# A change to a kernel

A Trainium2 kernel in raw Bass. Each change is traced through the code before it is run; then its result is given, and at the end why.

## The inputs

From the reference program:

~~~python
D_MODEL = 2048
BATCH = 1
SEQ = 256
DEPTH = 2
N_A_LAYERS = DEPTH // 2
N_B_LAYERS = DEPTH - N_A_LAYERS
MEM_LEN = 256
MEM_HEADS = 4
MEM_HEAD_DIM = 128
MEM_WIDTH = MEM_HEADS * MEM_HEAD_DIM
MIX_WIDTH = D_MODEL
POOL_WIDTH = MIX_WIDTH - MEM_WIDTH
POOL_WINDOWS = (2, 4, 8, 16)
N_POOL_GROUPS = len(POOL_WINDOWS)
POOL_GROUP = POOL_WIDTH // N_POOL_GROUPS
DIFF_HEAD_DIM = 64
DIFF_V_DIM = 2 * DIFF_HEAD_DIM
DIFF_HEADS = POOL_WIDTH // DIFF_V_DIM
DIFF_QK_WIDTH = DIFF_HEADS * DIFF_HEAD_DIM
DIFF_V_WIDTH = DIFF_HEADS * DIFF_V_DIM
KV_WIDTH = 2 * DIFF_QK_WIDTH + DIFF_V_WIDTH
ROPE_THETA = 500000.0
ROPE_DIM = DIFF_HEAD_DIM // 4
D_FF = 4 * D_MODEL
Q_BLOCK = 128
EPS = 1e-6
NEG_INF = -1e30
DEPTH_2 = 1
LRU_WIDTH = D_MODEL
LRU_BLOCKS = 16
LRU_BLOCK_DIM = LRU_WIDTH // LRU_BLOCKS
LRU_C = 8.0
CONV_WIDTH = 4
CONV_LEFT = 2
N_HEADS = 16
N_KV_HEADS = 4
HEAD_DIM = 128
GROUP = N_HEADS // N_KV_HEADS
ATTN_WIDTH = N_HEADS * HEAD_DIM
KV_WIDTH_2 = N_KV_HEADS * HEAD_DIM
def setup_inputs(seed=0):
    out = dict(first_inputs(seed))
    for name, value in second_inputs(seed + 1).items():
        if name != "x":
            out[name + "_2"] = value
    return out
def setup_inputs(seed=0):
    import zlib
    import numpy as np
    out = dict(_drawn_inputs(seed))
    spreads = {}
    factors = {'mix_norm': 5.922,
     'mem_norm': 8.0,
     'mem_q_norm': 8.0,
     'mem_k_norm': 8.0,
     'ffn_norm': 3.266,
     'kv_norm': 6.663,
     'k_norm': 8.0,
     'q_norm': 8.0,
     'subln_norm': 63.282,
     'norm_pre_w_2': 10.231,
     'conv_b_2': 16.898,
     'lru_b_r_2': 64.0,
     'lru_b_i_2': 64.0,
     'attn_sink_2': 200.0,
     'norm_post_w_2': 106.059}
    for name, (base, spread) in spreads.items():
        noise = np.random.default_rng([zlib.crc32(name.encode()), seed]).standard_normal(out[name].shape)
        drawn = base * np.exp(spread * noise) if base else spread * noise
        out[name] = __import__('jax').numpy.asarray(drawn.astype(out[name].dtype))
    for name, factor in factors.items():
        out[name] = (out[name] * factor).astype(out[name].dtype)
    return out
~~~

## The kernel

This version passes the check below. Parts that the changes do not touch are left out, as marked.

~~~python
import itertools
import math
from contextlib import ExitStack
import numpy as np
import concourse.bass as bass
from concourse import mybir
P = 128
TOK = 256
TB = TOK // P
D = 2048
NK = D // P
GW = 512
SLAB_K = 2
NSLAB = NK // SLAB_K
SLAB = SLAB_K * GW
RAW = 4
# ... lines 17 to 25 left out
QKW = DH * DK
# ... lines 27 to 38 left out
                  ("mem1", NK), ("pre", NK), ("mq0", 1), ("mq1", 1), ("mk0", 1), ("mk1", 1), ("subln", 1),
                  ("pscale", POOLW // P), ("convw", 4 * LB), ("convb", LB), ("br", 2 * LB), ("bi", 2 * LB),
                  ("lam", 2 * LB)):
    PCOL[_name] = _at
    _at += _n
# ... lines 44 to 49 stand in the diff
NCON = CR2 + 2 * TB * ROPE2
class N:
    def __init__(self, base, coef=0, reg=None):
        self.base, self.coef, self.reg = base, coef, reg
    def __mul__(self, k):
# ... lines 55 to 64 left out
def at(n):
    v = n.v if isinstance(n, N) else n
    assert not isinstance(v, int) or v > 0
    return v
class Group:
    def __init__(self, w, row, col, src, order=None, pieces=None, fold=None):
        self.w, self.row, self.col, self.src, self.fold = w, row, col, src, fold
# ... lines 72 to 74 left out
class Schedule:
# ... lines 76 to 85 left out
        self.info = {}
# ... lines 87 to 91 left out
    def at(self, eng, slab, name, *args):
        self.steps[eng].setdefault(slab, []).append((name, args))
    def weave(self, a, b, first):
        order = [(a, k) for k in first[0]] + [(b, k) for k in first[0]]
        for part in first[1:]:
            order += [(a, k) for k in part] + [(b, k) for k in part]
        assert len(order) == 2 * NSLAB
        for i, (g, k) in enumerate(order):
# ... lines 100 to 108 left out
    def epilogue(self, g, kind, *args, late=False):
        s = self.end(g)
        self.at("act", s + (2 if late else 1), "epi_" + kind, g, *args)
        self.at("dve", s + (3 if late else 1), "epi_" + kind, g, *args)
    def tail(self, slab_pe, slab_split, source, dst, kt, gain=None, lent=None):
# ... lines 114 to 121 left out
    def turned(self, slab_turn, slab_split, source, dst, kt, gain=None, room="u0"):
# ... lines 123 to 130 left out
    def attention(self, j, p):
        for name, off in (("in", 0), ("score", 1), ("pt", 5), ("pv", 6), ("ot", 7)):
            self.at("pe", p + off, "att_" + name, j)
        for name, off in (("qk", 3), ("exp", 4), ("pt", 8), ("hi", 10)):
# ... lines 135 to 137 left out
    def roomy(self, j, p):
        for name, off in (("in", 0), ("score", 1), ("pt", 5), ("pv", 7), ("ot", 9)):
            self.at("pe", p + off, "att_" + name, j)
        for name, off in (("qk", 3), ("exp", 5), ("pt", 8), ("hi", 11)):
# ... lines 142 to 144 left out
    def pair(self, i, p, score, pt):
        for name, at in (("in", p), ("score", score), ("pt", pt)):
            self.at("pe", at, "dif_" + name, i)
        for name, at, *a in (("qk", p + 3), ("exp", score + 4, 0), ("exp", score + 5, 1), ("pt", pt + 3)):
            self.at("act", at, "dif_" + name, i, *a)
        for name, at, a in (("smx", score + 3, 0), ("smx", score + 4, 1), ("prob", score + 5, 0),
                            ("prob", score + 6, 1)):
# ... lines 152 to 169 left out
def plan():
    sc = Schedule()
    S = NSLAB
# ... lines 173 to 188 left out
    sc.groups[q].need[0] = [("tail_lo", sc.tails - 1)]
# ... lines 190 to 215 left out
    def project_out(layer, src, dst, rst_ffn, first_order=None, need=(), woven=None):
# ... lines 217 to 231 left out
    def ffn(layer, rst, a, z, next_rst, next_gain):
        first = sc.group(f"w_ff1{layer}", 0, 0, a)
        sc.fed_late(first)
        sc.loops[first + 1] = dict(layer=layer, tail0=sc.tails, staged0=sc.staged, turn0=sc.turns, rst=rst, a=a, z=z)
        for _ in range(8 * (NCHUNK - 1)):
# ... lines 237 to 268 left out
        return sc.group(w, 0, col, 0, pieces=pieces, fold=fold)
# ... lines 270 to 282 left out
    sc.info.update(mem=(g0, m0), v=(v0, v1, v2), pv=(None, v1, None))
# ... lines 284 to 295 left out
    sc.epilogue(m1, "memv")
# ... lines 297 to 333 left out
    for i, g in enumerate(qs):
        sc.epilogue(g, "store", "u", 5, GW * i, late=True)
# ... lines 336 to 338 left out
    sc.epilogue(k, "store", "k2", 5, 0, late=True)
    sc.epilogue(v, "store", "v2", 5, 0, late=True)
# ... lines 341 to 343 left out
    for i, g in enumerate(ga):
        sc.epilogue(g, "silu", sc.halves, sc.tails, i, 0, late=True)
# ... lines 346 to 349 left out
    for i, g in enumerate(ul):
        sc.epilogue(g, "stage", sc.tails, late=True)
        sc.turned(S * (g + 1) + 4, S * (g + 1) + 12, ("out", g), "ut", 4 * i, room="x")
    gl = [sc.group("w_in_2", 0, D + GW * i, 0) for i in range(4)]
    for i, g in enumerate(gl):
        sc.epilogue(g, "silu", sc.halves, sc.tails, 4, 0, late=True)
# ... lines 356 to 364 left out
    for i, g in enumerate(ml):
        sc.epilogue(g, "sigm", sc.halves, sc.tails, 4, i, late=True)
# ... lines 367 to 380 left out
    for i in range(4):
# ... lines 382 to 388 left out
        sc.epilogue(a, "proj_a", i)
        sc.epilogue(b, "proj_b", sc.tails)
        if i < 3:
            sc.turned(S * (b + 1) + 1, S * (b + 2) + 1, ("out", b), 0, 4 * i, room="kv")
        else:
            sc.tail(S * (b + 1) + 3, S * (b + 1) + 5, ("out", b), 0, 4 * i)
    sc.at("pool", S * (b + 1) + 1, "x_back", a)
    for i in range(4):
        g = sc.group("w_out_2", 0, GW * i, 0)
# ... lines 398 to 404 stand in the diff
    ALU, ACT, AX = mybir.AluOpType, mybir.ActivationFunctionType, mybir.AxisListType
    sc = plan()
    S = NSLAB
    GALL = len(sc.groups)
    ctx = ExitStack()
    with ctx:
        place = {}
        def sb(name, cols, dt=f32):
            at = nc.sbuf_base
            place[name] = (at, at + 4 * cols)
            return ctx.enter_context(nc.sbuf_tensor(name, [P, cols], dt))
        def sem(name):
            return ctx.enter_context(nc.semaphore(name))
        raw = sb("raw", RAW * SLAB)
        whi, wlo = sb("whi", RAW * SLAB, f32r), sb("wlo", RAW * SLAB, f32r)
        sets = [(sb("set0_hi", NK * TOK, f32r), sb("set0_lo", NK * TOK, f32r)),
# ... lines 421 to 426 left out
        qk = sb("qk", 4 * TOK)
# ... lines 428 to 438 left out
        sets.append(tuple(nc.alloc_sbuf_tensor_at(n, [P, NK * TOK], f32r, offset=at[0])
# ... lines 440 to 453 left out
        gpost = u[:, 0:D]
# ... lines 455 to 465 left out
        fin_ss, fin_rs = small[:, 120:128], small[:, 128:130]
        lruc = sb("lruc", 4 * 2 * LB)
        xhs = ob
        acc = [ctx.enter_context(nc.psum_tensor(f"acc{i}", [P, TB * GW], f32)) for i in range(2)]
# ... lines 470 to 476 left out
        def pair_t(i):
            if i in (0, 2, 4):
                return two(stage_b, 2 * TOK)
            return two(qk, 2 * TOK) if i == 1 else tokens(u, POOLW, GW, D)
        def quad_bank(i):
            lent = sc.info["pv"][i]
            return tp if lent is None else acc[lent % 2]
        pair_score, pair_prob = (tp, sd), (prob, prob_b)
        def tail_bank(lent):
# ... lines 486 to 489 left out
            return tp if lent is None else acc[lent % 2]
# ... lines 491 to 501 left out
        ld = [sem(f"slab_loaded{i}") for i in range(RAW)]
        w_hi, w_lo, mm = sem("w_hi"), sem("w_lo"), sem("slab_multiplied")
        out_of = [sem("group_out0"), sem("group_out1")]
        names = ("tail_tp", "tail_hi", "tail_lo", "shuffled", "staged", "x_stat", "rstd_ok", "stage_th",
                 "att_in", "att_qk", "att_score", "att_smx", "att_exp", "att_prob", "att_pt", "att_ptc",
                 "att_pv", "att_o", "att_ot", "att_hi", "att_lo", "dif_in", "dif_qk", "dif_score",
                 "dif_smx", "dif_exp", "dif_prob", "dif_pt", "dif_ptc", "dif_pv", "dif_o",
                 "norm_square", "norm_sum", "rope_gain", "hgain_in",
                 "mk_norm", "mk_tp", "mk_t", "mq_norm", "q_norm", "k_norm", "rope",
# ... lines 511 to 517 stand in the diff
                 "x_out", "x_again", "ga_out", "ga_in", "mg_out", "mg_in", "lw0_in", "lw1_in", "post_in",
                 "out_done")
        sm = {n: sem(n) for n in names}
        block = ctx.enter_context(nc.Block())
        W = {}
        for i in range(2):
            for n in ("w_in", "w_out", "w_mem_kv", "w_ff1", "w_ff2"):
                W[f"{n}{i}"] = A[n][i]
# ... lines 526 to 531 stand in the diff
            return t[:, 0:TB * width].rearrange("p (b n) -> p b n", b=TB)[:, :, lo:lo + n]
        def two(t, n=GW):
            return t[:, 0:TB * n].rearrange("p (b n) -> p b n", b=TB)
        def gout(g):
            g = g if isinstance(g, N) else N(g)
            return out_of[g.base % 2], at(g.half() + 1)
        def headwise(kind, i):
# ... lines 539 to 551 left out
            return [kv[:, 2 * POOLW * b + 2 * QKW + GW * i:2 * POOLW * b + 2 * QKW + GW * (i + 1)]
                    .rearrange("p (h d) -> p h d", d=DV) for b in range(TB)], DV, None, sm["sub_ok"]
# ... lines 554 to 561 left out
        def loads(g, s):
            per = S // RAW
            pieces = [i for i, info in enumerate(sc.groups) if info.pieces]
            more = per * len([i for i in pieces if i < g.base])
            if g.base in pieces:
                more += s // RAW + 1
            return g * per + (s // RAW + 1 + more * (SLAB_K - 1))
        def segments():
            g = 0
            while g < GALL:
# ... lines 572 to 585 left out
        def source_ready(eng, src):
            kind = src[0]
            if kind == "mem":
                eng.wait_ge(sm[f"mem{src[1]}_in"], 16)
            elif kind == "mem1":
                eng.wait_ge(sm["mem2b_in" if src[1] % 2 else "mem2a_in"], at(16 * (src[1] // 2 + 1)))
            elif kind == "sub":
                eng.wait_ge(sm["sub_ok"], at(src[1] + 1))
            elif kind == "x0":
                eng.wait_ge(sm["x_in"], 16)
            elif kind == "x":
                s, n = gout(src[2])
                eng.wait_ge(s, n)
            elif kind == "out":
                s, n = gout(src[1])
                eng.wait_ge(s, n)
            elif kind == "staged":
                eng.wait_ge(sm["staged"], at(src[1] + 1))
        def source_rows(src, b):
            kind = src[0]
            if kind == "mem1":
                return mkv[:, TB * GW * (src[1] % 2) + GW * b:][:, 0:GW]
            if kind == "sub":
                return kv[:, 2 * POOLW * b + 2 * QKW + GW * src[1]:][:, 0:GW]
            if kind == "mem":
                return mem[:, D * b + GW * src[1]:][:, 0:GW]
            if kind in ("x", "x0", "x1"):
                return x[:, D * b + GW * src[1]:][:, 0:GW]
            return stage_b[:, GW * b:GW * (b + 1)]
        def source_tile(src, j, b):
            return source_rows(src, b)[:, P * j:P * (j + 1)]
        @block.sync
        def _(sp):
            def slab(g, s, w, row, col, k, pieces=None):
                n = g * S + s
                if n.base >= RAW:
                    sp.wait_ge(w_lo, at(n + (1 - RAW)))
                k = k * SLAB_K * P
                rows = (row + k).v
                dst = raw[:, (s % RAW) * SLAB:(s % RAW + 1) * SLAB]
                if isinstance(rows, int):
                    src = w[rows:rows + SLAB_K * P, :]
                else:
                    src = w[bass.ds(rows, SLAB_K * P), :]
                if pieces:
                    src = src[:, 0:2 * QKW].rearrange("(t p) (m c) -> p t m c", p=P, m=2)
                    dst = dst.rearrange("p (t m c) -> p t m c", t=SLAB_K, m=2)
                    for k in range(SLAB_K):
                        sp.dma_start(dst[:, k], src[:, k, :, col.base:col.base + GW // 2])\
                            .then_inc(ld[s % RAW], 16)
                else:
                    c = col.v
                    src = src[:, c:c + GW] if isinstance(c, int) else src[:, bass.ds(c, GW)]
                    sp.dma_start(dst.rearrange("p (t n) -> p t n", t=SLAB_K),
                                 src.rearrange("(t p) n -> p t n", p=P)).then_inc(ld[s % RAW], 16)
            def memory(i):
                sp.dma_start(tokens(mem, GW * i, GW, D),
                             A["mem"][0].rearrange("(b p) n -> p b n", p=P)[:, :, GW * i:GW * (i + 1)])\
                    .then_inc(sm[f"mem{i}_in"], 16)
            for kind, g, info in segments():
                if kind == "group":
                    for s in range(S):
                        if g == 0 and s < D // GW:
                            memory(s)
                        of, k, _, _ = sc.slab_of(g, s)
                        of = sc.groups[of]
                        slab(N(g), s, W[of.w], N(of.row), N(of.col), k, of.pieces)
                else:
                    with sp.Fori(0, NCHUNK - 1) as c:
                        cc = N(0, 1, c)
                        for k, (w, r, col, _) in enumerate(loop_groups(info, cc)):
# ... lines 657 to 667 stand in the diff
            pool.wait_ge(sm["mem3_in"], 16)
            dma(x[:].rearrange("p (b n) -> p b n", b=TB),
                A["x"][0].rearrange("(b p) n -> p b n", p=P)).then_inc(sm["x_in"], 16)
            for w, at_ in enumerate((RQN, RKN)):
                for half in range(2):
# ... lines 673 to 696 left out
            def gate_store(i, g):
                pool.wait_ge(*gout(g))
# ... lines 699 to 705 left out
            def merge_store(i, g):
                pool.wait_ge(*gout(g))
                dma(mg_dram[:, 2 * GW * i:2 * GW * (i + 1)], stage_b[:]).then_inc(sm["mg_out"], 16)
            def merge_load(i, a):
# ... lines 710 to 712 left out
                else:
                    s, n = gout(a - 1)
# ... lines 715 to 718 left out
            def lru_w(n):
# ... lines 720 to 722 left out
                for k, w in enumerate(("lru_w_r_2", "lru_w_i_2")):
                    dma(dst[:, :, k, :], A[w][0, :, n].rearrange("d i j -> i d j"))\
                        .then_inc(sm[f"lw{n % 2}_in"], 16)
            def x_back(a):
                pool.wait_ge(mm, at(S * (a + 1)))
                pool.wait_ge(sm["x_out"], 16)
                dma(x[:], x_dram).then_inc(sm["x_again"], 16)
                dma(gpost, A["post"]).then_inc(sm["post_in"], 16)
# ... lines 731 to 743 left out
            for g, info in list(sc.loops.items()) + [(GALL + 1, None)]:
# ... lines 745 to 751 left out
        def _(act):
            A_ = nc.scalar.activation
            chain = [0]
            def link(ins):
                chain[0] += 1
                ins.then_inc(sm["act_step"], 1)
                act.wait_ge(sm["act_step"], chain[0])
            def hi(g, s, fold=None):
                n = g * S + s
                act.wait_ge(ld[s % RAW], at(loads(g, s) * 16))
                if n.base >= RAW:
                    act.wait_ge(mm, at(n + (1 - RAW)))
                c = slice((s % RAW) * SLAB, (s % RAW + 1) * SLAB)
                if fold is None:
                    A_(whi[:, c], raw[:, c], ACT.Copy).then_inc(w_hi, 1)
                    return
                for t, c in rows_of(s):
                    ins = A_(whi[:, c], raw[:, c], ACT.Copy, scale=gain_of(fold, SLAB_K * s + t))
                ins.then_inc(w_hi, 1)
            def acc_of(g):
                g = g if isinstance(g, N) else N(g)
                act.wait_ge(mm, at(sc.end(g.base) if g.reg is None else g * S + S))
# ... lines 774 to 815 left out
            def epi_tanh(g, n, tails, stored, merged):
                act.wait_ge(sm["rstd_ok"], 6)
                act.wait_ge(*gout(g - 1))
                a, _ = acc_of(g)
# ... lines 820 to 823 left out
            def epi_last(g, i):
                a, _ = acc_of(g)
                for b in range(TB):
                    ins = A_(qk[:, GW * b:GW * (b + 1)], a[:, GW * b:GW * (b + 1)], ACT.Square,
                             accum_out=fin_ss[:, 4 * b + i:4 * b + i + 1])
                ins.then_inc(sm["ysq_ok"], 1)
# ... lines 830 to 844 left out
            def norm_square(kind, i, g, n):
                if g is None:
                    act.wait_ge(sm["dif_o"], i + 1)
                else:
                    act.wait_ge(*gout(g))
                if n:
                    act.wait_ge(sm["norm_sum"], n)
                views, d, _, _ = headwise(kind, i)
# ... lines 853 to 903 left out
            def att_exp(j):
                act.wait_ge(sm["att_smx"], at(j + 1))
                _, nmx, den, _ = stats[0]
                if j < B2J:
                    for r in range(4):
                        ins = A_(prob[:, TOK * r:TOK * (r + 1)], sd[:, TOK * r:TOK * (r + 1)], ACT.Exp,
                                 bias=nmx[:, r:r + 1], scale=query_scales(j)[:, r // 2, r % 2:r % 2 + 1],
                                 accum_out=den[:, r:r + 1])
# ... lines 912 to 918 left out
            def att_pt(j):
                act.wait_ge(sm["att_pt"], at(j + 1))
                A_(qk[:], sd[:], ACT.Copy).then_inc(sm["att_ptc"], 1)
            def dif_qk(i):
# ... lines 923 to 925 left out
                for m in range(2):
                    c = slice(2 * TOK * m, 2 * TOK * (m + 1))
                    ins = A_(qk[:, c], sd[:, c], ACT.Copy, scale=hgain[:, m:m + 1])
                ins.then_inc(sm["dif_qk"], 1)
            def dif_exp(i, hh):
                act.wait_ge(sm["dif_smx"], 2 * i + hh + 1)
                _, nmx, den, _ = stats[hh]
                for r in range(4):
                    pr = causal(pair_prob[hh], r)
                    ins = A_(pr, pr, ACT.Exp, bias=nmx[:, r:r + 1], scale=pair_scales(i, hh)[:, r // 2, r % 2:r % 2 + 1],
                             accum_out=den[:, r:r + 1])
                ins.then_inc(sm["dif_exp"], 1)
            def dif_pt(i):
                act.wait_ge(sm["dif_pt"], i + 1)
                A_(pair_t(i)[:, :, 0:3 * P], two(tp, 2 * TOK)[:, :, 0:3 * P], ACT.Copy).then_inc(sm["dif_ptc"], 1)
            def dif_out(i):
                act.wait_ge(sm["dif_pv"], i + 1)
                o = tokens(kv, 2 * QKW + GW * i, GW, 2 * POOLW)
                A_(o.rearrange("p b (h d) -> p h b d", d=DV),
# ... lines 945 to 947 left out
            def att_hi(j):
                act.wait_ge(sm["att_ot"], at(j + 1))
                kt = att_dst(j)
                A_(sets[1][0][:, TOK * kt:TOK * (kt + 2)], sd[:, 0:2 * TOK], ACT.Copy).then_inc(sm["att_hi"], 1)
            def pool_mid(i):
                act.wait_ge(sm["pool_mix"], at(i + 1))
                A_(qk[:, 0:PGT * TOK], sd[:, 0:PGT * TOK], ACT.Copy).then_inc(sm["pool_mid"], 1)
            def pool_hi(i):
                act.wait_ge(sm["pool_mm"], at(i + 1))
                for t in range(PGT):
                    kt = PGT * i + t
                    c = PCOL["pscale"] + kt
                    ins = A_(sets[1][0][:, TOK * kt:TOK * (kt + 1)], sd[:, TOK * t:TOK * (t + 1)], ACT.Copy,
                             scale=par[:, c:c + 1])
                ins.then_inc(sm["pool_hi"], 1)
            def gates(n):
# ... lines 964 to 967 left out
                for d in range(2):
                    for k in range(2):
                        c = (2 + k) * 2 * LB + LB * d + n
                        o = (2 * k + d) * TOK
                        ins = A_(prob[:, o:o + TOK], sd[:, (2 * d + k) * TOK:(2 * d + k + 1) * TOK],
                                 ACT.Tanh, bias=lruc[:, c:c + 1], scale=0.5)
                link(ins)
                for d in range(2):
                    th = prob[:, d * TOK:(d + 1) * TOK]
                    c, m = LB * d + n, 2 * LB + LB * d + n
                    A_(qk[:, d * TOK:(d + 1) * TOK], th, ACT.Exp,
                       bias=lruc[:, m:m + 1], scale=lruc[:, m:m + 1])
                    ins = A_(qk[:, (2 + d) * TOK:(3 + d) * TOK], th, ACT.Tanh,
                             bias=lruc[:, c:c + 1], scale=lruc[:, c:c + 1])
                ins.then_inc(sm["gates_ok"], 1)
            def root(n):
                act.wait_ge(sm["lru_sq"], n + 1)
                A_(addend, addend, ACT.Sqrt, scale=0.25).then_inc(sm["lru_root"], 1)
            def lru_hi(n):
                act.wait_ge(sm["lru_ok"], at(n + 1))
                A_(sets[2][0][:, TOK * n:TOK * (n + 1)], scan[:, 0:TOK], ACT.Copy).then_inc(sm["lru_hi"], 1)
            def lambda_exps():
                act.wait_ge(sm["lamx_ok"], 1)
                A_(lamv[:, 2:4], lamv[:, 0:2], ACT.Exp).then_inc(sm["lame_ok"], 1)
                A_(lruc[:, 6 * LB:8 * LB], lruc[:, 0:2 * LB], ACT.Exp, scale=-1.0).then_inc(sm["lexp_ok"], 1)
# ... lines 993 to 1010 left out
            for kind, g, info in segments():
# ... lines 1012 to 1015 left out
                else:
                    with act.Fori(0, NCHUNK - 1) as c:
                        cc = N(0, 1, c)
                        for k in range(8):
                            for s in range(S):
# ... lines 1021 to 1023 left out
                                if s == 1 and 1 <= k < 4:
                                    n = cc * 3 + (info["turn0"] + k - 1)
                                    tail(cc * 4 + (info["tail0"] + k - 1), info["z"], 4 * (k - 1), None, ("turned", n, "u0"))
                                if s == 1 and k < 4:
                                    epi_relu2(cc * 8 + (g + k - 1), info["rst"], q, t)
# ... lines 1029 to 1034 stand in the diff
            chain = [0]
            def link(ins):
                chain[0] += 1
                ins.then_inc(sm["dve_step"], 1)
                dve.wait_ge(sm["dve_step"], chain[0])
            def lo(g, s, fold=None):
                dve.wait_ge(w_hi, at(g * S + (s + 1)))
                if fold is not None:
                    for t, c in rows_of(s):
                        ins = V.scalar_tensor_tensor(out=wlo[:, c], in0=raw[:, c], scalar=gain_of(fold, SLAB_K * s + t),
                                                     in1=whi[:, c].bitcast(f32), op0=ALU.mult, op1=ALU.subtract)
                    ins.then_inc(w_lo, 1)
                    return
                c = slice((s % RAW) * SLAB, (s % RAW + 1) * SLAB)
                V.tensor_tensor(wlo[:, c], raw[:, c], whi[:, c].bitcast(f32), ALU.subtract).then_inc(w_lo, 1)
            def acc_of(g):
                g = g if isinstance(g, N) else N(g)
                dve.wait_ge(mm, at(sc.end(g.base) if g.reg is None else g * S + S))
                return acc[g.base % 2], out_of[g.base % 2]
            def rms(dst, ssq, n, count):
                v, h = small[:, 130:130 + count], small[:, 146:146 + count]
                i32 = mybir.dt.int32
                link(V.tensor_scalar(v, ssq, 1.0 / n, EPS, ALU.mult, ALU.add))
                link(V.tensor_scalar(h.bitcast(i32), v.bitcast(i32), 1, None, ALU.logical_shift_right))
                link(V.tensor_scalar(dst.bitcast(i32), h.bitcast(i32), -1.0, float(0x5F3759DF), ALU.mult,
                                     ALU.add))
                for k in range(3):
                    link(V.tensor_tensor(h, dst, v, ALU.mult))
                    link(V.scalar_tensor_tensor(out=h, in0=h, scalar=-0.5, in1=dst, op0=ALU.mult, op1=ALU.mult))
                    ins = V.scalar_tensor_tensor(out=dst, in0=h, scalar=1.5, in1=dst, op0=ALU.add, op1=ALU.mult)
                    if k < 2:
                        link(ins)
                return ins
            def epi_add(g, col):
                a, done = acc_of(g)
                xs = tokens(x, col, GW, D)
                V.tensor_tensor(xs, two(a), xs, ALU.add).then_inc(done, 1)
            def epi_relu2(g, k, q, tails):
                dve.wait_ge(*gout(g))
# ... lines 1074 to 1081 left out
            def epi_silu(g, n, tails, stored, merged):
# ... lines 1083 to 1085 left out
                link(V.tensor_scalar(stage_a[:], stage_a[:], 1.0, None, ALU.add))
                for b in range(TB):
                    c = slice(GW * b, GW * (b + 1))
# ... lines 1089 to 1091 left out
            def epi_sigm(g, n, tails, stored, merged):
                dve.wait_ge(sm["stage_th"], at(n + 1))
                stage_b_free(tails, stored, merged)
                V.tensor_scalar(stage_b[:], stage_a[:], 0.5, 0.5, ALU.mult, ALU.add).then_inc(out_of[g % 2], 1)
# ... lines 1096 to 1099 left out
            def epi_proj_b(g, tails):
# ... lines 1101 to 1103 left out
                V.tensor_tensor(stage_b[:], stage_b[:], stage_a[:], ALU.add).then_inc(done, 1)
            def x_rstd(k):
                dve.wait_ge(sm["x_stat"], at(4 * (k + 1)))
                link(V.tensor_reduce(rstd[k], sumsq[k].rearrange("p (b n) -> p b n", b=TB), AX.X, ALU.add))
                if k == 5:
                    link(rms(rstd[k], rstd[k], D, TB))
                    V.tensor_scalar(half_rstd, rstd[k], 0.5, None, ALU.mult).then_inc(sm["rstd_ok"], 1)
                else:
                    rms(rstd[k], rstd[k], D, TB).then_inc(sm["rstd_ok"], 1)
            def tail(t, dst, kt, gain, lent=None):
# ... lines 1114 to 1134 left out
                h, l = sets[dst]
# ... lines 1136 to 1165 left out
            def norm_sum(kind, i, g, n):
                _, d, _, _ = headwise(kind, i)
# ... lines 1168 to 1171 left out
            def norm_root(kind, i, g, n):
                _, d, _, told = headwise(kind, i)
# ... lines 1174 to 1190 left out
            def norm_rope(kind, i, g, n):
                views, _, table, told = headwise(kind, i)
# ... lines 1193 to 1225 left out
            def rope2(where, i, g):
                dve.wait_ge(*gout(g))
# ... lines 1228 to 1234 left out
            def att_smx(j):
# ... lines 1236 to 1238 left out
                mx, nmx, _, _ = stats[0]
# ... lines 1240 to 1262 left out
            def att_prob(j):
                dve.wait_ge(sm["att_exp"], at(j + 1))
                _, _, den, rden = stats[0]
# ... lines 1266 to 1268 left out
            def dif_smx(i, hh):
# ... lines 1270 to 1274 left out
                mx, nmx, _, _ = stats[hh]
# ... lines 1276 to 1287 left out
            def dif_prob(i, hh):
                dve.wait_ge(sm["dif_exp"], 2 * i + hh + 1)
                _, _, den, rden = stats[hh]
# ... lines 1291 to 1336 left out
            def lru_const():
                pad = ut.rearrange("p (n t) -> p n t", t=UTW)
                V.memset(pad[:, :, 0:2], 0.0)
                V.memset(pad[:, :, UTW - 1:UTW], 0.0).then_inc(sm["ut_pad"], 1)
            def conv(n):
                dve.wait_ge(sm["tail_hi"], at(sc.info["ut"] + n // 4 + 1))
                dve.wait_ge(sm["tail_lo"], sc.info["ut"] + n // 4 + 1)
                dve.wait_ge(sm["ut_pad"], 1)
# ... lines 1345 to 1382 left out
            def lru_lo(n):
                dve.wait_ge(sm["lru_hi"], at(n + 1))
                h, l = sets[2]
                c = slice(TOK * n, TOK * (n + 1))
                V.tensor_tensor(l[:, c], scan[:, 0:TOK], h[:, c].bitcast(f32), ALU.subtract)\
                    .then_inc(sm["lru_lo"], 1)
            def lambda_sums():
# ... lines 1390 to 1397 left out
                V.tensor_reduce(lamv[:, 0:2], ob[:, 0:2 * DK].rearrange("p (n d) -> p n d", d=DK), AX.X, ALU.add)
# ... lines 1399 to 1403 left out
                V.tensor_tensor(lruc[:, 0:w], lruc[:, 0:w], lam, ALU.max).then_inc(sm["lamx_ok"], 1)
            def lambda_done():
                dve.wait_ge(sm["lame_ok"], 1)
                link(V.tensor_tensor(lamv[:, 2:3], lamv[:, 3:4], lamv[:, 2:3], ALU.subtract))
                link(V.tensor_scalar(lamv[:, 2:3], lamv[:, 2:3], -LAM_INIT, None, ALU.add))
            def softplus(part):
# ... lines 1410 to 1412 left out
                if part == 0:
                    dve.wait_ge(sm["lexp_ok"], 1)
                    link(V.tensor_scalar(s, e, 2.0, None, ALU.add))
# ... lines 1416 to 1418 left out
                    link(V.tensor_scalar(pl, s2, 1.0 / 19, 1.0 / 17, ALU.mult, ALU.add))
                for k in ((15, 13, 11, 9), (7, 5, 3, 1))[part]:
                    link(V.tensor_tensor(pl, pl, s2, ALU.mult))
                    link(V.tensor_scalar(pl, pl, 1.0 / k, None, ALU.add))
# ... lines 1423 to 1426 left out
                link(V.scalar_tensor_tensor(out=pl, in0=pl, scalar=2.0, in1=s, op0=ALU.mult, op1=ALU.add))
# ... lines 1428 to 1433 left out
            def epi_last(g, i):
                if i == 0:
                    dve.wait_ge(sm["post_in"], 16)
                dve.wait_ge(sm["ysq_ok"], i + 1)
                a, done = acc_of(g)
                for b in range(TB):
                    ins = V.tensor_tensor(y[:, D * b + GW * i:D * b + GW * (i + 1)], a[:, GW * b:GW * (b + 1)],
                                          gpost[:, GW * i:GW * (i + 1)], ALU.mult)
# ... lines 1442 to 1458 left out
            for kind, g, info in segments():
# ... lines 1460 to 1463 left out
                else:
                    with dve.Fori(0, NCHUNK - 1) as c:
                        cc = N(0, 1, c)
                        for k in range(8):
                            for s in range(S):
# ... lines 1469 to 1477 left out
                                if s == 5 and k == 3:
                                    tail(t, info["z"], 4 * k, None)
                                if s == 1 and k >= 4:
                                    a, done = acc_of(cc * 8 + (g + k - 1))
# ... lines 1482 to 1498 stand in the diff
                if begins:
                    if of.base >= 2:
                        pe.wait_ge(out_of[of.base % 2], at(of.half()))
                    if of.reg is None and of.base in sc.lent:
                        pe.wait_ge(sm["tail_lo"], sc.lent[of.base])
                h, l = sets[src]
                for t in range(SLAB_K):
                    kt = k * SLAB_K + t
                    c = slice((s % RAW) * SLAB + GW * t, (s % RAW) * SLAB + GW * (t + 1))
                    for b in range(TB):
                        tok = slice(TOK * kt + P * b, TOK * kt + P * (b + 1))
                        first, last = begins and t == 0, ends and t == SLAB_K - 1
                        o = a[:, GW * b:GW * (b + 1)]
                        T.matmul(o, h[:, tok], whi[:, c], start=first, stop=False)
                        T.matmul(o, h[:, tok], wlo[:, c], start=False, stop=False)
                        ins = T.matmul(o, l[:, tok], whi[:, c], start=False, stop=last)
                ins.then_inc(mm, 1)
            def tail(t, src, lent=None):
                t = t if isinstance(t, N) else N(t)
                tp = tail_bank(lent)
                source_ready(pe, src)
                if lent == "sd":
                    pe.wait_ge(sm["dif_smx"], 2 * NPAIR)
                elif lent is not None:
                    pe.wait_ge(*gout(lent))
                if at_least_one(t):
                    pe.wait_ge(sm["tail_lo"], at(t))
                for j in range(4):
                    for b in range(TB):
                        o = TOK * j + P * b
                        ins = T.transpose(tp[:, o:o + P], source_tile(src, j, b), ident)
                ins.then_inc(sm["tail_tp"], 1)
            def mk_tp(l):
# ... lines 1532 to 1534 left out
                for h in range(MH):
                    for b in range(TB):
                        o = TOK * h + P * b
                        ins = T.transpose(sd[:, o:o + P], mkv[:, GW * b + MD * h:][:, 0:MD], ident)
                ins.then_inc(sm["mk_tp"], 1)
            def att_in(j):
                if j:
                    pe.wait_ge(sm["att_lo"], at(j))
                if j < B2J:
# ... lines 1544 to 1546 left out
                    for h in range(2):
                        for b in range(TB):
                            c = D * b + POOLW + MD * (2 * (j % 2) + h)
                            ins = T.transpose(sd[:, (2 * h + b) * P:(2 * h + b + 1) * P], u[:, c:c + MD], ident)
                else:
                    i = j - B2J
                    pe.wait_ge(sm["rope"], 5)
                    for h in range(2):
                        for b in range(TB):
                            c = D * b + HD2 * (2 * i + h)
                            T.transpose(sd[:, (2 * h + b) * P:(2 * h + b + 1) * P], u[:, c:c + HD2], ident)
                    for b in range(TB):
                        c = GW * b + HD2 * (i // 2)
                        ins = T.transpose(sd[:, (4 + b) * P:(5 + b) * P], mkv[:, c:c + HD2], ident)
                ins.then_inc(sm["att_in"], 1)
            def att_score(j):
                pe.wait_ge(sm["att_qk"], at(j + 1))
                for r in range(4):
# ... lines 1565 to 1567 left out
                    else:
                        k = qk[:, 4 * P:6 * P]
                    ins = T.matmul(sd[:, TOK * r:TOK * (r + 1)], qk[:, P * r:P * (r + 1)], k, start=True, stop=True)
                ins.then_inc(sm["att_score"], 1)
            def att_pt(j):
                pe.wait_ge(sm["att_prob"], at(j + 1))
                for o in range(8):
                    ins = T.transpose(sd[:, P * o:P * (o + 1)], prob[:, P * o:P * (o + 1)], ident)
                ins.then_inc(sm["att_pt"], 1)
            def att_pv(j):
                pe.wait_ge(sm["att_ptc"], at(j + 1))
                pe.wait_ge(*gout((sc.info["mem"][j // (MH // 2)] if j < B2J else sc.info["k2"]) + 1))
                for r in range(4):
                    for k in range(2):
# ... lines 1582 to 1585 left out
                        ins = T.matmul(sd[:, P * r:P * (r + 1)], qk[:, (2 * r + k) * P:(2 * r + k + 1) * P],
                                       mkv[:, c:c + P], start=k == 0, stop=k == 1)
                ins.then_inc(sm["att_pv"], 1)
            def dif_in(i):
# ... lines 1590 to 1596 left out
                for m in range(2):
                    for b in range(TB):
# ... lines 1599 to 1601 left out
                        T.transpose(sd[:, o:o + P], u[:, cq:cq + P], ident)
                        ins = T.transpose(sd[:, 4 * P + o:5 * P + o], kv[:, ck:ck + P], ident)
                ins.then_inc(sm["dif_in"], 1)
            def dif_score(i):
# ... lines 1606 to 1612 left out
                for r in range(4):
                    kc = 4 * P + 2 * P * (r // 2)
                    for hh in range(2):
                        of = slice(DK * hh, DK * (hh + 1))
                        ins = T.matmul(causal(pair_score[hh], r), qk[of, P * r:P * (r + 1)],
                                       qk[of, kc:kc + P * (r % 2 + 1)], start=True, stop=True)
                ins.then_inc(sm["dif_score"], 1)
            def dif_pt(i):
                pe.wait_ge(sm["dif_prob"], 2 * i + 2)
                for hh in range(2):
                    for o in range(3):
                        c = 2 * TOK * hh + P * o
                        ins = T.transpose(tp[:, c:c + P], pair_prob[hh][:, P * o:P * (o + 1)], ident)
                ins.then_inc(sm["dif_pt"], 1)
            def dif_pv(i):
                pe.wait_ge(sm["dif_ptc"], 2 * i + 2)
                pe.wait_ge(*gout(sc.info["v"][i]))
                for h in range(4):
                    pt = pair_t(2 * i + h // 2)[:, h % 2]
                    for b, k, first, last in ((0, 0, True, True), (1, 0, True, False), (1, 1, False, True)):
# ... lines 1633 to 1635 left out
                        ins = T.matmul(quad_bank(i)[:, t:t + P], pt[:, o:o + P], kv[:, c:c + DV], start=first,
                                       stop=last)
                ins.then_inc(sm["dif_pv"], 1)
            def att_ot(j):
                pe.wait_ge(sm["att_o"], at(j + 1))
                for r in range(4):
                    ins = T.transpose(sd[:, P * r:P * (r + 1)], ob[:, P * r:P * (r + 1)], ident)
                ins.then_inc(sm["att_ot"], 1)
            def pool_mix(i, g):
# ... lines 1645 to 1648 left out
                s, n = gout(g)
                pe.wait_ge(s, n)
                s, n = gout(g - 1)
                pe.wait_ge(s, n)
                for t in range(PGT):
                    for b in range(TB):
                        c = D * b + PG * i + P * t
                        m = (TB * i + b) * TOK
                        ins = T.matmul(sd[:, TOK * t:TOK * (t + 1)], u[:, c:c + P], poolm[:, m:m + TOK],
                                       start=b == 0, stop=b == TB - 1)
                ins.then_inc(sm["pool_mix"], 1)
            def pool_mm(i):
# ... lines 1661 to 1663 left out
                for o in range(PGT):
                    for k in range(PGT):
                        ins = T.matmul(sd[:, TOK * o:TOK * (o + 1)], w[:, PG * k + P * o:PG * k + P * (o + 1)],
                                       qk[:, TOK * k:TOK * (k + 1)], start=k == 0, stop=k == PGT - 1)
                ins.then_inc(sm["pool_mm"], 1)
            def gates(n):
# ... lines 1670 to 1674 left out
                for d in range(2):
                    for k in range(2):
                        o = 2 * d + k
                        w = lw[:, ((n % 2) * 4 + o) * P:((n % 2) * 4 + o + 1) * P]
                        ins = T.matmul(sd[:, TOK * o:TOK * (o + 1)], w, xhs[:, TOK * (n % 2):TOK * (n % 2 + 1)],
# ... lines 1680 to 1685 left out
                for name, args in sc.steps["pe"].get(slab, ()):
                    steps[name](*args)
            pe.wait_ge(sm["ident_in"], 16)
            run(-1)
# ... lines 1690 to 1695 stand in the diff
                        slab(N(g), s, N(of), k, sc.groups[of].src, begins, ends)
                        run(S * g + s)
                else:
                    with pe.Fori(0, NCHUNK - 1) as c:
                        cc = N(0, 1, c)
                        for k, (w, r, col, src) in enumerate(loop_groups(info, cc)):
                            for s in range(S):
# ... lines 1703 to 1706 left out
                                slab(of, s, of, s, src, s == 0, s == S - 1)
                                if s == 3 and k == 3:
                                    tail(cc * 4 + (info["tail0"] + k), ("staged", cc * 4 + (info["staged0"] + k)))
def constants():
# ... lines 1711 to 1713 left out
    tok = np.arange(TOK)
    q = (np.arange(P)[:, None, None] + P * np.arange(TB)[None, :, None])
    key = tok[None, None, :]
# ... lines 1717 to 1719 left out
    for col, half in ((CR1, ROPE1), (CR2, ROPE2)):
        inv = (f(THETA) ** (-(np.arange(half, dtype=f) * f(2)) / f(2 * half))).astype(f)
        ang = (tok.astype(f)[:, None] * inv[None, :]).astype(f).astype(np.float64)
# ... lines 1723 to 1726 left out
    for i, w in enumerate(WINDOWS):
        src, dst = tok[:, None], tok[None, :]
        pm[i] = np.where((src <= dst) & (src > dst - w), f(1) / np.minimum(dst + 1, w).astype(f), f(0))
# ... lines 1730 to 1732 left out
def packed(inputs):
    def tiles(a):
        return np.asarray(a).reshape(-1, P).T
# ... lines 1736 to 1750 left out
def kernel(**inputs):
# ... lines 1752 to 1759 left out
    arrays.update(const=const, poolm=poolm, par=par, row=row,
                  post=np.tile(inputs["norm_post_w_2"][0][None, :], (P, 1)))
    nc = bacc.Bacc("TRN2", target_bir_lowering=False, num_devices=1)
    args, sent = {}, {}
    for n, a in arrays.items():
        sent["in_" + n] = np.ascontiguousarray(a)
        args[n] = nc.dram_tensor("in_" + n, a.shape, mybir.dt.from_np(a.dtype), kind="ExternalInput").ap()
# ... lines 1767 to 1769 left out
~~~

## The check

Each version is built for the chip and then run in the instruction-level simulator with its race detector on. The run must end, and the outputs must be finite and agree with the reference within bounds. A version can fail by a data race, a semaphore race, a deadlock, NaN or inf, wrong values, a read of memory that it has not written, or a refusal by the build. The simulator fills memory that was never written with NaN and refuses most reads of bytes that still belong to an earlier tile. The race detector takes semaphore waits and drains, with what follows from them, as order. Queue order serves between TensorE's matmuls and transposes, except in the row-tile case below; on another engine it does not order a compute instruction's write after an earlier compute instruction's read, whatever the distance. It also counts as data races, when nothing orders them, two engines on one PSUM bank and 32-partition quadrant, reads included; two matmuls from different row tiles of one tiling mode into one bank and quadrant; and two Pool instructions in which different Q7 cores both read or both write the same 16 partitions, the cores being counted from each operand's start partition. A wait on an engine's compute instruction covers its earlier compute instructions. Most reads of SBUF or PSUM bytes last written under another tensor's name are refused, padding included.

## Change 1, to the kernel above

~~~diff
--- before.py
+++ after.py
@@ -44,6 +44,7 @@
 NPAR = _at
 RKN, RQN, RSINK, RLAM = 0, DK, 2 * DK, 2 * DK + H2
 NROW = RLAM + 4 * DK
+FINAL = ((0, 0, 2 * GW), (0, 2 * GW, 2 * GW), (1, 0, 2 * GW), (1, 2 * GW, GW), (1, 3 * GW, GW))
 CID, CCAUS, CBAND = 0, P, P + 3 * P
 CR1 = CBAND + 2 * TOK
 CR2 = CR1 + 2 * TB * ROPE1
@@ -398,7 +399,8 @@
         if i == 0:
             sc.groups[g].need[0] = [("tail_lo", sc.tails - 1)]
             sc.groups[g].need[S - 2] = [("tail_lo", sc.tails)]
-        sc.epilogue(g, "last", i)
+        if i < 3:
+            sc.epilogue(g, "last", i)
     return sc
 def build(nc, A, out):
     f32, f32r = mybir.dt.float32, mybir.dt.float32r
@@ -511,7 +513,7 @@
                  "pool_mix", "pool_mid", "pool_mm", "pool_hi", "pool_lo",
                  "conv_ok", "gates_pe", "gates_ok", "lru_sq", "lru_root", "lru_ok",
                  "lru_hi", "lru_lo", "lruc_ok", "lexp_ok",
-                 "sub_ok", "lamx_ok", "lame_ok", "dve_step", "act_step", "ysq_ok", "fin_ok", "ut_pad",
+                 "sub_ok", "lamx_ok", "lame_ok", "dve_step", "act_step", "ysq_ok", "half_out", "fin_ok", "ut_pad",
                  "mem0_in", "mem1_in", "mem2_in", "mem3_in", "x_in", "ident_in",
                  "con_in", "par_in", "row_in", "pm_in", "pw0_in",
                  "pw1_in", "mem2a_in", "mem2b_in",
@@ -526,6 +528,11 @@
         W["w_kv"] = A["w_kv"]
         for n in ("w_in_2", "w_proj_a_2", "w_proj_b_2", "w_out_2"):
             W[n] = A[n][0]
+        def last_half(eng, b):
+            if b == 0:
+                eng.wait_ge(sm["half_out"], 1)
+            else:
+                eng.wait_ge(mm, S * GALL)
         def rows_of(s):
             return [(t, slice((s % RAW) * SLAB + GW * t, (s % RAW) * SLAB + GW * (t + 1))) for t in range(SLAB_K)]
         def tokens(t, lo, n, width):
@@ -657,11 +664,10 @@
                             for s in range(S):
                                 slab(cc * 8 + (g + k), s, W[w], r, col, s)
             o = out[0].rearrange("(b p) n -> p b n", p=P)
-            for i in range(2 * TB):
-                b, c = i // 2, D // 2 * (i % 2)
-                sp.wait_ge(sm["fin_ok"], at(i + 1))
-                sp.dma_start(o[:, b, c:c + D // 2], y[:, D * b + c:D * b + c + D // 2]).then_inc(sm["out_done"], 16)
-            sp.wait_ge(sm["out_done"], 16 * 2 * TB)
+            for i, (b, c, n) in enumerate(FINAL):
+                sp.wait_ge(sm["fin_ok"], i + 1)
+                sp.dma_start(o[:, b, c:c + n], y[:, D * b + c:D * b + c + n]).then_inc(sm["out_done"], 16)
+            sp.wait_ge(sm["out_done"], 16 * len(FINAL))
         @block.gpsimd
         def _(pool):
             dma = nc.gpsimd.dma_start
@@ -1029,6 +1035,10 @@
                                 if s == 5 and k == 3:
                                     tail(t, info["z"], 4 * k, None)
             run(S * GALL + 1)
+            for b in range(TB):
+                last_half(act, b)
+                A_(qk[:, GW * b:GW * (b + 1)], acc[(GALL - 1) % 2][:, GW * b:GW * (b + 1)], ACT.Square,
+                   accum_out=fin_ss[:, 4 * b + 3:4 * b + 4]).then_inc(sm["ysq_ok"], 1)
         @block.vector
         def _(dve):
             V = nc.vector
@@ -1482,17 +1492,42 @@
                                     xs = tokens(x, GW * (k - 4), GW, D)
                                     V.tensor_tensor(xs, two(a), xs, ALU.add).then_inc(done, 1)
             run(S * GALL + 1)
-            dve.wait_ge(*gout(GALL - 1))
-            link(V.tensor_reduce(fin_rs, fin_ss.rearrange("p (b n) -> p b n", b=TB), AX.X, ALU.add))
-            link(rms(fin_rs, fin_rs, D, TB))
             dve.wait_ge(sm["x_again"], 16)
-            for i in range(2 * TB):
-                b, c = i // 2, slice(D // 2 * i, D // 2 * (i + 1))
-                V.scalar_tensor_tensor(out=y[:, c], in0=y[:, c], scalar=fin_rs[:, b:b + 1], in1=x[:, c],
-                                       op0=ALU.mult, op1=ALU.add).then_inc(sm["fin_ok"], 1)
+            for b in range(TB):
+                last_half(dve, b)
+                dve.wait_ge(sm["ysq_ok"], 4 + b)
+                c = 3 * GW
+                V.tensor_tensor(y[:, D * b + c:D * b + c + GW], acc[(GALL - 1) % 2][:, GW * b:GW * (b + 1)],
+                                gpost[:, c:c + GW], ALU.mult)
+                link(V.tensor_reduce(fin_rs[:, b:b + 1], fin_ss[:, 4 * b:4 * b + 4], AX.X, ALU.add))
+                link(rms(fin_rs[:, b:b + 1], fin_rs[:, b:b + 1], D, 1))
+                for _, c, n in FINAL[2 * b:2 * b + 2 + b]:
+                    c = slice(D * b + c, D * b + c + n)
+                    V.scalar_tensor_tensor(out=y[:, c], in0=y[:, c], scalar=fin_rs[:, b:b + 1], in1=x[:, c],
+                                           op0=ALU.mult, op1=ALU.add).then_inc(sm["fin_ok"], 1)
         @block.tensor
         def _(pe):
             T = nc.tensor
+            def products(a, src, s, k, b, first, last):
+                h, l = sets[src]
+                for t in range(SLAB_K):
+                    kt = k * SLAB_K + t
+                    c = slice((s % RAW) * SLAB + GW * t, (s % RAW) * SLAB + GW * (t + 1))
+                    tok = slice(TOK * kt + P * b, TOK * kt + P * (b + 1))
+                    o = a[:, GW * b:GW * (b + 1)]
+                    T.matmul(o, h[:, tok], whi[:, c], start=first and t == 0, stop=False)
+                    T.matmul(o, h[:, tok], wlo[:, c], start=False, stop=False)
+                    ins = T.matmul(o, l[:, tok], whi[:, c], start=False, stop=last and t == SLAB_K - 1)
+                return ins
+            def last_slabs(g, src):
+                for b in range(TB):
+                    for s in range(S - RAW, S):
+                        pe.wait_ge(w_lo, S * g + s + 1)
+                        ins = products(acc[g % 2], src, s, s, b, False, s == S - 1)
+                        if b:
+                            ins.then_inc(mm, 1)
+                    if b == 0:
+                        ins.then_inc(sm["half_out"], 1)
             def slab(g, s, of, k, src, begins, ends):
                 pe.wait_ge(w_lo, at(g * S + (s + 1)))
                 a = acc[of.base % 2]
@@ -1690,6 +1725,9 @@
             for kind, g, info in segments():
                 if kind == "group":
                     for s in range(S):
+                        if g == GALL - 1 and s == S - RAW:
+                            last_slabs(g, info.src)
+                            break
                         for name, count in info.need.get(s, ()):
                             pe.wait_ge(sm[name], at(count))
                         of, k, begins, ends = sc.slab_of(g, s)
~~~

### Trace

1. The hunks, in order.
 - `FINAL`: five output pieces (block, column, width).
 - `plan`: `epi_last` scheduled for `i < 3` only; group GALL-1 loses its ACT and DVE epilogue and its increment of `out_of[(GALL-1) % 2]`.
 - `names`: new semaphore `half_out`.
 - `last_half(eng, b)`: waits `half_out` 1 for b=0, `mm` S*GALL for b=1.
 - SP: five output DMAs, waits on `fin_ok` 1..5, `out_done` 80.
 - ACT: after `run(S * GALL + 1)`, two Squares from `acc` into `qk`, sums into `fin_ss` columns 3 and 7, `ysq_ok` +1 each.
 - DVE: the wait on `gout(GALL - 1)` goes; the finish runs per token block.
 - PE: `products`, `last_slabs`, and a `break` at slab S-RAW of the last group.

2. Constants. D=2048, P=128, NK=16, SLAB_K=2, so S=8; RAW=4, TB=2, GW=512. The special path takes slabs 4..7, in slots 0..3.
 `FINAL[2 * b:2 * b + 2 + b]` gives [0:2] for b=0: columns 0-1023 and 1024-2047. For b=1 it gives [2:5]: 0-1023, 1024-1535, 1536-2047. Both blocks are covered once, in the order in which SP counts `fin_ok`.

3. Can slabs 4..7 all be resident while PE goes over them twice? Let base = 8*(GALL-1). ACT `hi` for slab 4 (n = base+4) waits `mm` >= n-3 = base+1, which slab 0 posts. Slab 7 waits base+4, which slab 3 posts. Slabs 0..3 take the ordinary path with `ins.then_inc(mm, 1)`. SP needs `w_lo` >= n-3 = base+4 for slab 7, which comes from `lo` of slab 3. Nothing needs an `mm` beyond base+4 to fill the four slots, so the w_lo waits base+5..base+8 are met. No cycle here.

4. Could a slot be overwritten between pass b=0 and pass b=1? The next load into slot 0 would be slab 8 of the last group, which does not exist. In any case `mm` moves only in the b=1 pass, after both halves of a slab are consumed. Final count: base+4 plus 4 = 8*GALL, equal to the wait in `last_half`.

5. Accumulation. Slab 0 starts each half: in `slab`, `first = begins and t == 0` for each b, each half filling 512 fp32 = 2 KiB. Each half is one PSUM bank, since one matmul output must fit a bank. `last_slabs` passes first=False, so every later product has start=False and adds; stop is set at s=7, t=1. Per bank the sequence is slabs 0..7 with the same three products as before. The k passed is s. Is the natural order right for this group? The group is made by `sc.group("w_out_2", 0, GW * i, 0)` with no order. Its sibling's `need[S - 2]` on the final tail, whose columns are the last four k-tiles (slabs 6 and 7), agrees with natural order. `slab_of` itself is left out.

6. What does the `break` drop? For slabs 4..7 it drops `info.need` waits and `run(S * g + s)`. Printed `need` entries in this loop are for `i == 0` only, and the tail_lo wait there precedes the last group on the same PE queue. Printed PE steps near the end are the tail at `S * (b + 1) + 3`, in the first w_out_2 group. Epilogues put steps on ACT and DVE only. So the printed lines lose no step; the wait on `out_of` for reuse of the accumulator sits at slab 0, before the break.

7. PSUM conflicts. After `half_out`, PE writes only the b=1 bank. ACT reads the b=0 bank after `half_out`; the increment rides on the last b=0 matmul, and the Trainium skill's page on TensorE says matmuls start and end in program order, so it covers all of b=0. DVE waits `ysq_ok` 4 before it reads the b=0 bank, so it follows ACT's read. For b=1 ACT waits `mm` 8*GALL and DVE waits the same and `ysq_ok` 5. While DVE reads bank 0, ACT may read bank 1: the Trainium skill's page on PSUM has collisions per bank and quadrant, so different banks are clean.

8. `ysq_ok` counts: `epi_last` for i=0,1,2 posts 3, then the tail posts 4 and 5, all from ACT. DVE's `epi_last` waits i+1 = 1..3, then 4 and 5. One engine posts them all, so no other increment can meet a wait. `ysq_ok` >= 4 also covers ACT's earlier writes of `fin_ss` columns 0..2, so the reduce of `fin_ss[:, 0:4]` reads written data. ACT may be writing column 7 then, which is another address.

9. DVE hazards without the removed wait. Does the in-place pass read `y` columns 1536-2047 before they land? `V.tensor_tensor(y[...])` has no increment, but the following `link(V.tensor_reduce(...))` waits for a later DVE instruction, and a wait covers the earlier ones. That also covers the `y` writes by `epi_last` 0..2, whose final one comes in the last group's early slabs.
 `rms` with count 1 uses `small[:, 130:131]` and `small[:, 146:147]`; dst is column 128 or 129. No overlap. For b=1 these scratch columns are rewritten, but every reader of them in b=0 was linked, the last by the outer `link(rms(...))`. The b=0 final passes, unlinked, read `fin_rs` column 0 and `y` block 0; b=1 writes column 1 and block 1.

10. Early write to `y`: block 0 columns 1536-2047 are now written while PE still reads sets[0], whi and wlo for b=1. Does `y` alias these? Its definition is left out. `epi_last` 0..2 already writes `y` at columns 1024-1535 and 2048-2560 while the last group multiplies from the same set and from the slab buffers; those blocks stand on both sides of the new range. No printed line puts a live operand between them.
 `qk` is rewritten by ACT early too, with columns 0-511 and 512-1023 as in `epi_last`; its former readers precede the i=0 epilogue, which wrote the same bytes.

11. Other waits. `x_again` is still awaited before `x` is read, and `post_in` was awaited at i==0 for `gpost`. The `out_of` increment that is gone had its printed waiter in the removed line. SP's DMAs read a `y` piece after its `fin_ok` count; DVE later writes other pieces only. The five completions share `out_done`, but only the total 80 is awaited.

12. Operands: [P,4] reduced to [P,1] along X, a [P,1] scalar pointer, one PSUM input in `tensor_tensor`, and an ACT Square with accum_out as in `epi_last`. All start at partition 0. One semaphore is added and no space.

13. Weighing. The riskiest new access is ACT's and DVE's reading of `acc` block 0 while PE is still multiplying. It closes on `ins.then_inc(sm["half_out"], 1)` after slab 7 of b=0, with the halves in separate banks, and on `ysq_ok` 4 between ACT and DVE. The counts of `mm`, `fin_ok` and `out_done` agree, and per-block arithmetic equals the former one. What remains open are left-out lines: `slab_of`, the alias of `y`, unseen `need` entries. The forecast is a pass.

Verdict before the run: it passes the check (chance of passing: 88 in 100).

### Result

The version passed the check. It also gave the right result on a Trainium2 chip.

## Why change 1 passed

A near version failed with a data race:

~~~text
PsumBankConflict: PSUM bank conflict (core 0): Activation READ(acc1) and the earlier DVE READ(acc1) both use PSUM bank 2, partitions 0-31, and nothing orders them: the earlier instruction is DVE instruction #2381 and engine Activation is only synchronized with DVE instructions through #2380.
Prior Instruction I-11728 : DVE TensorTensor wait:S[half_out]>=1 out=[dt.float32@kv_set+1536:[[6144, 128], [1, 512]]] in=[dt.float32@acc1_set:[[1024, 128], [1, 512]], dt.float32@u_set+1536:[[4096, 128], [1, 512]]] op=AluOpType.mult 
[cut]
~~~

From that version to this one:

~~~diff
--- before.py
+++ after.py
@@ -1496,8 +1496,8 @@
             for b in range(TB):
                 last_half(dve, b)
+                dve.wait_ge(sm["ysq_ok"], 4 + b)
                 c = 3 * GW
                 V.tensor_tensor(y[:, D * b + c:D * b + c + GW], acc[(GALL - 1) % 2][:, GW * b:GW * (b + 1)],
                                 gpost[:, c:c + GW], ALU.mult)
-                dve.wait_ge(sm["ysq_ok"], 4 + b)
                 link(V.tensor_reduce(fin_rs[:, b:b + 1], fin_ss[:, 4 * b:4 * b + 4], AX.X, ALU.add))
                 link(rms(fin_rs[:, b:b + 1], fin_rs[:, b:b + 1], D, 1))
~~~

The weakest place is the early reading of the last accumulator by two engines. Both ACT's Square and DVE's multiply by `gpost` read `acc[(GALL - 1) % 2][:, GW * b:GW * (b + 1)]`, and `last_half` releases both on the same event: `half_out` for b=0, `mm` for b=1. That event orders each after PE, but not ACT against DVE. The line that does is `dve.wait_ge(sm["ysq_ok"], 4 + b)` in front of `V.tensor_tensor`: ACT posts counts 4 and 5 on the Squares themselves, so DVE's read follows ACT's.

The near version had this wait after the multiply, where it guarded only the reduce of `fin_ss`. Its message names that pair: DVE instruction #2381, TensorTensor, waiting only `S[half_out]>=1`, and an Activation READ of acc1, both in bank 2, with ACT synchronized through #2380 only.

The deciding rule is that two engines may not use one PSUM bank and quadrant unordered, two reads included. The message applies it, and the Trainium skill's page on PSUM states it as a measured hardware error. The near version on a chip: not run. ACT's b=1 read may overlap DVE's b=0 read because the halves are separate banks. PE's b=1 writes are apart from the b=0 readers for the same reason.

The trace in hindsight. Step 7 decided it: `ysq_ok` 4 puts DVE's read after ACT's, and it cites the bank and quadrant rule. Its "DVE reads bank 0, ACT may read bank 1" holds only within the accumulator; the message places acc1's first half in bank 2, so the second, 2 KiB on, is bank 3. Step 10's "2048-2560" should be 2048-2559, being D=2048 plus 512 columns. It is also wrong that this block is written while the last group multiplies: `epi_last` for i=0 writes it, and that is over before the last group begins. Of the printed epilogues only i=2 falls in the last group, and it writes columns 1024-1535 and 3072-3583, which still lie on both sides of the new range. The other numbers recount correctly. Steps 5, 6 and 10 leaned on left-out lines: `slab_of`, unseen `need` entries and the place of `y`. The pass settles these for the simulator, and the right chip result agrees; the message shows `y` in `kv_set`.

To carry over. When a change lets two engines start on a PSUM accumulator at the same PE signal, check for a wait between those two engines before the second one's read, since two reads of one bank and quadrant also collide.
